# A change to a kernel

A Trainium2 kernel in raw Bass. Each change is traced through the code before it is run; then its result is given, and at the end why.

## The inputs

From the reference program:

~~~python
D_MODEL = 1024
BATCH = 1
SEQ = 512
DEPTH = 2
DEC_BATCH = 8
DEC_SEQ = 8
PAST_LEN = 1024
PAGE_SIZE = 128
N_A = DEPTH // 2
N_B = DEPTH - N_A
A_HEADS = 8
A_DK = 128
A_DV = 128
A_QK = A_HEADS * A_DK
A_VD = A_HEADS * A_DV
QKV_W = 2 * A_QK + A_VD
A_IN = QKV_W + A_VD + 2 * A_HEADS
A_CONV = 4
A_CHUNK = 64
B_HEADS = 8
B_DH = 64
B_VD = 2 * B_DH
B_QD = 2 * B_HEADS * B_DH
B_KVD = B_QD + B_HEADS * B_VD
ROPE_THETA = 10000.0
Q_BLOCK = 128
D_FF = 2816
F_CONV = 3
EPS = 1e-6
kernel_name = 'yoco_gdn_diffattn_convffn_step'
_drawn_inputs = setup_inputs
def setup_inputs(seed: int = 0) -> dict:
    key = jax.random.key(seed)
    ks = iter(jax.random.split(key, 40))
    f32 = jnp.float32
    def nrm(shape, scale):
        return jax.random.normal(next(ks), shape, f32) * scale
    def gain(shape):
        return 1.0 + nrm(shape, 0.02)
    n_pages = PAST_LEN // PAGE_SIZE
    n_used = DEC_BATCH * n_pages
    n_pool = n_used + max(n_used // 4, 1)
    page_table = jax.random.permutation(next(ks), n_pool)[:n_used].reshape(
        DEC_BATCH, n_pages).astype(jnp.int32)
    A = jax.random.uniform(next(ks), (N_A, A_HEADS), f32, 1.0, 16.0)
    dt = jnp.exp(jax.random.uniform(next(ks), (N_A, A_HEADS), f32, math.log(1e-3), math.log(1e-1)))
    return {
        'x_prompt': nrm((BATCH, SEQ, D_MODEL), 1.0),
        'x_sample': nrm((DEC_BATCH, DEC_SEQ, D_MODEL), 1.0),
        'state_delta': nrm((N_A, DEC_BATCH, A_HEADS, A_DK, A_DV), 0.1),
        'state_dconv': nrm((N_A, DEC_BATCH, A_CONV - 1, QKV_W), 1.0),
        'state_fconv': nrm((DEPTH, DEC_BATCH, F_CONV - 1, D_FF), 1.0),
        'cache_k': nrm((n_pool, PAGE_SIZE, 2 * B_HEADS, B_DH), 1.0),
        'cache_v': nrm((n_pool, PAGE_SIZE, B_HEADS, B_VD), 1.0),
        'page_table': page_table,
        'a_norm': gain((N_A, D_MODEL)),
        'a_w_in': nrm((N_A, D_MODEL, A_IN), D_MODEL ** -0.5),
        'a_conv_w': nrm((N_A, A_CONV, QKV_W), A_CONV ** -0.5),
        'a_A_log': jnp.log(A),
        'a_dt_bias': dt + jnp.log(-jnp.expm1(-dt)),
        'a_o_gain': gain((N_A, A_DV)),
        'a_w_out': nrm((N_A, A_VD, D_MODEL), A_VD ** -0.5),
        'kv_norm': gain((D_MODEL,)),
        'w_kv': nrm((D_MODEL, B_KVD), D_MODEL ** -0.5),
        'b_norm': gain((N_B, D_MODEL)),
        'b_w_q': nrm((N_B, D_MODEL, B_QD), D_MODEL ** -0.5),
        'b_lambda': nrm((N_B, 4, B_DH), 0.1),
        'b_subln': gain((N_B, B_VD)),
        'b_w_out': nrm((N_B, B_HEADS * B_VD, D_MODEL), (B_HEADS * B_VD) ** -0.5),
        'f_norm': gain((DEPTH, D_MODEL)),
        'f_w_up': nrm((DEPTH, D_MODEL, 2 * D_FF), D_MODEL ** -0.5),
        'f_conv_w': nrm((DEPTH, F_CONV, D_FF), F_CONV ** -0.5),
        'f_w_down': nrm((DEPTH, D_FF, D_MODEL), D_FF ** -0.5),
        'final_norm': gain((D_MODEL,)),
    }
def setup_inputs(seed=0):
    import zlib
    import numpy as np
    out = dict(_drawn_inputs(seed))
    spreads = {}
    factors = {'a_o_gain': 3.75, 'kv_norm': 2.85, 'b_norm': 5.566, 'b_subln': 6.295, 'final_norm': 2.79}
    for name, (base, spread) in spreads.items():
        noise = np.random.default_rng([zlib.crc32(name.encode()), seed]).standard_normal(out[name].shape)
        drawn = base * np.exp(spread * noise) if base else spread * noise
        out[name] = __import__('jax').numpy.asarray(drawn.astype(out[name].dtype))
    for name, factor in factors.items():
        out[name] = (out[name] * factor).astype(out[name].dtype)
    return out
~~~

## The kernel

This version passes the check below. Parts that the changes do not touch are left out, as marked.

~~~python
from contextlib import ExitStack
import concourse.bass as bass
from concourse import mybir
F32 = mybir.dt.float32
FR = mybir.dt.float32r
I32 = mybir.dt.int32
BF = mybir.dt.bfloat16
ALU = mybir.AluOpType
ACT = mybir.ActivationFunctionType
AX = mybir.AxisListType
P = 128
D = 1024
KB = D // P
SEQ = 512
NS = 8
TS = 8
ST = NS * TS
T = SEQ + ST
# ... lines 19 to 21 left out
H = 8
QKV = 3 * H * P
NQ = QKV // P
A_IN = QKV + H * P + 2 * H
CA = 4
# ... lines 27 to 37 left out
LA = SEQ + CA - 1 + NS * SA
LF = SEQ + CF - 1 + NS * SF
RA = NS * (CA - 1) + CA
# ... lines 41 to 46 left out
C_ID, C_ONE, C_PROMPT, C_SAMPLE = 0, 128, 256, 768
# ... lines 48 to 54 left out
C_END = 2706
O_BASE = 16512
O_HT = 0
O_ACC = O_HT + KB * T
O_SQ = O_ACC + T
O_RB = O_SQ + T
O_C = O_RB + T
# ... lines 62 to 64 left out
O_W = O_NT + 2 * KB * TD
O_R = O_W + 12288
END = 53144
def yoco_step(nc, io):
# ... lines 69 to 75 left out
    with ctx:
# ... lines 77 to 86 left out
        PS = ctx.enter_context(nc.psum_tensor("PS", [P, 8, 512], F32))
# ... lines 88 to 112 left out
        hT = at(O_HT, KB, T)
# ... lines 114 to 116 left out
        acc, sq, rb = at(O_ACC, T), at(O_SQ, T), at(O_RB, T)
        C = at(O_C, C_END)
# ... lines 119 to 121 left out
        def small(*shape):
# ... lines 123 to 129 left out
        gT = small(KB, 6)
        hgT = small(2)
        eps = small(1)
        one = small(1)
        tick = small(1)
        bst, gst = [small(4) for _ in range(2)], [small(4) for _ in range(2)]
        alog, dtb = small(H), small(H)
        beta, gate = small(NT + 1, H), small(NT + 1, H)
        sp1, sp2, sp3 = small(NT + 1, H), small(NT + 1, H), small(NT + 1, H)
        betaS, gateS = small(4), small(4)
        rt = small(NT + 1)
        lamv = at(O_R + 14000, 4, 64)
        lamt = at(O_R + 14256, 2, 64)
        lams = small(2)
        lame = small(2)
        nlam = small(1)
        rowc = small(1)
        gx16 = small(4, 16)
        egS = small(4, 16)
        taps = [small(RA) for _ in range(2)]
        NU = NT * H + 4
        scal = small(8, NU)
        gs_all = [small(8, 4) for _ in range(2)]
        gs = [(v[:, 0, :], v[:, 1:4, :].rearrange("p a b -> p (a b)"), v[:, 4, :], v[:, 5, :], v[:, 6, :], v[:, 7, :])
              for v in gs_all]
        tock = small(1)
        esum, nrm = small(3, NU), small(2 * NU)
        nmx, lsum, rl, cmix = small(4, 2), small(4, 2), small(4, 2), small(4)
        dnm, dl, drl = small(1), small(1), small(1)
        class Slots:
            def __init__(self, off, n, cols, raw=None):
                w = KB * cols
                self.n = n
                if raw is None:
                    raw = off
                else:
                    off -= n * w
                self.raw = [at(raw + i * w, KB, cols) for i in range(n)]
                self.raw2 = [at(raw + i * w, w) for i in range(n)]
# ... lines 169 to 173 left out
        inW = Slots(O_W, 2, P)
        oq = O_W + 6 * KB * P
        qkvT = at(oq, NQ, T)
        oz = oq + NQ * T
        zT = at(oz, H, T)
        o = oz + H * T
        X = at(oq, NT + 1, D)
        rowsG = at(oq + (NT + 1) * D, D)
        rowsH = at(oq + (NT + 2) * D, P)
# ... lines 183 to 189 stand in the diff
        cstA = at(o + 4 * LA, NQ, RA)
        tailA = at(o + 4 * LA + NQ * RA, NQ, TA)
        rowsA = at(o + 4 * LA + NQ * (RA + TA), QKV)
        gB = at(O_NT, 16, 512)
# ... lines 194 to 219 left out
        sel = at(o + KRING * D + 288, ST)
# ... lines 221 to 224 left out
        KTn = at(o, H, ST); o += H * ST
# ... lines 226 to 231 left out
        Pd = at(o, PAST + ST); o += PAST + ST
# ... lines 233 to 235 left out
        ident_b, causal_b, new_b = at_b(O_ACC, P), at_b(O_ACC + 64, P), at_b(O_ACC + 128, NS * ST)
        sqp, sqs = at(O_NT, H, SEQ), at(O_SQ, H, ST)
# ... lines 238 to 240 left out
        ld_c, ld_x, ld_g, ld_ra, ld_sm, ld_pt = (sem(n) for n in (
            "ld_c", "ld_x", "ld_g", "ld_ra", "ld_sm", "ld_pt"))
        ld_in = [sem(f"ld_in{n}") for n in range(2)]
# ... lines 244 to 254 left out
        ct_done, ct_evac = sem("ct_done"), sem("ct_evac")
        xt_done, h_ready = sem("xt_done"), sem("h_ready")
        acc_ready, nrm_mm, rb_ready, n_ready = sem("acc_ready"), sem("nrm_mm"), sem("rb_ready"), sem("n_ready")
        w_g, w_hi, w_lo = sem("w_g"), sem("w_hi"), sem("w_lo")
# ... lines 259 to 263 left out
        sq_ready, sq_used, ab_ev = sem("sq_ready"), sem("sq_used"), sem("ab_ev")
# ... lines 265 to 292 left out
        d_scores = PS.rearrange("p b n -> p (b n)")[:, 4 * 512:4 * 512 + PAST + ST]
# ... lines 294 to 296 left out
        W_IN, W_WO, W_UP, W_KV = 0, [32, 120], [40, 128], 108
# ... lines 298 to 304 left out
        def bc(v, n):
            return v.unsqueeze(2).to_broadcast([v.shape[0], v.shape[1], n])
        def bu(v, n):
            return v.unsqueeze(1).to_broadcast([v.shape[0], n, v.shape[1]])
# ... lines 309 to 341 left out
        block = ctx.enter_context(nc.Block())
        @block.sync
        def _(sp):
            for s, n in ((cm_evac, 2), (siluA, 2), (tailA_done, 2), (up_act, 2), (up_tail, 2), (act_lo, 2), (dn_ev, 4), (d_o, 1),
# ... lines 346 to 369 stand in the diff
            def stream(w, slots, sems, iters, done, base, started=False):
                if not started:
                    first_two(w, slots, sems)
                with sp.Fori(1, iters) as i:
# ... lines 374 to 380 stand in the diff
            sp.wait_ge(gdv[1], NT * len(R_DVE))
            sp.wait_ge(gac[1], NT * len(R_ACT))
            sp.wait_ge(gpl[1], NT * len(R_POOL))
            for u in range(4):
# ... lines 385 to 390 left out
            first_two(w_out, woutA.raw, ld_wo)
# ... lines 392 to 396 left out
            stream(w_out, woutA.raw, ld_wo, 4, w_lo, W_WO[0], True)
            sp.wait_ge(s_out, 16 * 9)
            def ffn(l):
# ... lines 400 to 403 left out
                for j in range(2):
                    for v in range(2):
                        sp.dma_start(upW.raw[2 * j + v], w[:, :, v * FF + j * P:v * FF + (j + 1) * P]
# ... lines 407 to 412 left out
                for p in range(3):
                    b0, nb = FB[p], NB[p]
                    with sp.Fori(0 if p else 1, nb // 2) as i:
                        for j in range(2):
                            for v in range(2):
                                sp.wait_ge(w_lo, 4 * i + (W_UP[l] + TB[p] + 2 * j + v - 3))
                                sp.dma_start(upW.raw[2 * j + v],
                                             w[:, :, bass.ds(v * FF + (b0 + j) * P + 2 * P * i, P)]
                                             ).then_inc(ld_up[2 * j + v], 16)
                    with sp.Fori(0, 2) as i:
                        for m in range(4):
                            sp.wait_ge(w_lo, 4 * i + (W_UP[l] + TB[p] + 2 * nb + m - 3))
                            sp.dma_start(upW.raw[m][:, 0:nb, :], w_down[:, b0:b0 + nb, bass.ds(4 * P * i + m * P, P)]
                                         ).then_inc(ld_up[m], 16)
                if l == 0:
                    for n in range(2):
                        sp.wait_ge(w_lo, W_UP[0] + FT - 2 + 2 * n)
                        sp.dma_start(kvW.raw[n], kvq[n]).then_inc(ld_kv[n], 16)
# ... lines 431 to 436 left out
            def out_kv(n):
                c = n % 2
                for t in range(NT + 1):
                    rows = P if t < NT else ST
                    m = 5 * c + t
                    if n < 2:
                        sp.wait_ge(rope_done, m + 1)
                        src, s = tok[m % 2][0:rows, :], out_k[m % 2]
                        kd, sd = p_k, s_k
                    else:
                        sp.wait_ge(v_done, m + 1)
                        src, s = (Vp[:, t, c * 512:(c + 1) * 512] if t < NT else Vn[0:ST, c * 512:(c + 1) * 512]), out_s
# ... lines 449 to 452 left out
            for n in range(2, 12):
                sp.wait_ge(w_lo, W_KV + n - 1)
                sp.dma_start(kvW.raw[n % 2], kvq[n]).then_inc(ld_kv[n % 2], 16)
                if n % 2 and 3 <= n < 11:
                    out_kv((n - 3) // 2)
            sp.wait_ge(kv_mm, 30)
            sp.wait_ge(kt_tr, 20)
# ... lines 460 to 466 stand in the diff
                    sp.wait_ge(free, count)
                sp.dma_start(slot, cache[bass.ds(idx, 1)].rearrange("a p h d -> p (a h d)")).then_inc(landed, 16)
            def k_page(s, j, dyn):
                page(cache_k, Kr[:, j % KRING], ld_kp[j], bass.ds(NPG * s + j, 1) if dyn else slice(NPG * s + j, NPG * s + j + 1),
# ... lines 471 to 491 left out
            stream(b_w_out[0].rearrange("(k p) n -> p k n", p=P), woutB.raw, ld_wo, 4, w_lo, W_WO[1])
            ffn(1)
            for t in range(NT + 1):
                sp.wait_ge(yt_evac, t + 1)
                rows = P if t < NT else ST
                dst = y_prompt[0, t * P:(t + 1) * P, :] if t < NT else y_sample.rearrange("s t d -> (s t) d")
                sp.dma_start(dst, ytok[t % 2][0:rows, :]).then_inc(out_y[t % 2], 16)
# ... lines 499 to 505 left out
        def _(pe):
            def mm(out, lhsT, rhs, start=True, stop=True):
                return nc.tensor.matmul(out, lhsT, rhs, start=start, stop=stop)
            def tr(out, in_, n=P):
                return nc.tensor.transpose(out, in_, ident[0:n, 0:n])
            pe.wait_ge(ld_c, 16)
            pe.wait_ge(ld_g, 16 * 8)
# ... lines 513 to 522 stand in the diff
                    pe.wait_ge(h_ready, m - 1)
                b = 3 + 2 * (m % 2)
# ... lines 525 to 530 stand in the diff
                return mm(out, wl, h, False, stop)
            def norm(n, bank, whole=True, tokens=None):
                pe.wait_ge(acc_ready, n + 1)
                for h in range(2 if whole else 0):
                    last = mm(PS[:, bank + h, 0:HALF], ones, acc[:, h * HALF:(h + 1) * HALF])
                if tokens is not None:
                    for t in range(NT):
                        mm(PS[:, tokens, t:t + 1], acc[:, t * P:(t + 1) * P], ones[:, 0:1])
                    mm(PS[0:ST, tokens, NT:NT + 1], acc[:, SEQ:T], ones[:, 0:1])
                    last = mm(PS[ST:P, tokens, NT:NT + 1], acc[:, SEQ:T], ones[:, 0:1])
                last.then_inc(nrm_mm, 1)
            def channels3(n2, w, wbase, h, l, base, heads=False, first=0, sums=False):
                with pe.Fori(first, n2) as i:
                    for n in range(2):
                        pe.wait_ge(w_lo, 2 * i + (wbase + n + 1))
# ... lines 546 to 558 left out
            def norm_sums(i, n):
                pe.wait_ge(sq_ready, 2 * i + (KB + n + 1))
                for t in range(NT):
                    mm(PS[:, 4, bass.ds(2 * i + (16 * t + n), 1)] if not isinstance(i, int) else
                       PS[:, 4, 16 * t + 2 * i + n:16 * t + 2 * i + n + 1], sqn[n][:, t * P:(t + 1) * P], ones[:, 0:1])
                mm(PS[:, 6, one_of(i)],
                   sqh[n], ones[:, 0:1], n == 0, n == 1
                   ).then_inc(sq_used, 1)
            def up(l, p):
                with pe.Fori(0, NB[p] // 2) as i:
                    for j in range(2):
# ... lines 570 to 572 left out
                        for v in range(2):
# ... lines 574 to 576 left out
                            pe.wait_ge(w_lo, 4 * i + (W_UP[l] + TB[p] + n + 1))
# ... lines 578 to 585 left out
            def down(l, p):
# ... lines 587 to 594 left out
                with pe.Fori(0, 2) as i:
                    for n in range(4):
# ... lines 597 to 603 left out
                        pe.wait_ge(w_lo, 4 * i + (W_UP[l] + TB[p] + 2 * nb + n + 1))
# ... lines 605 to 612 left out
            pe.wait_ge(h_ready, KB)
            pe.wait_ge(ct_evac, 2)
            pe.wait_ge(ab_x, 1)
            for h in range(2):
                for k in range(KB):
                    last = mm(PS[0:16, h, 0:HALF], wabg[:, k, :], hT[:, k, h * HALF:(h + 1) * HALF],
                              k == 0, k == KB - 1)
            last.then_inc(ab_mm, 1)
            norm(0, 4, True, 6)
            pe.wait_ge(ab_ev, 1)
            for t in range(NT + 1):
# ... lines 624 to 629 stand in the diff
            for n in range(2):
                norm_sums(H - 1, n)
            pe.wait_ge(gates, 1)
            for c, tri, end in ((0, C_PROMPT, ones), (NT * H, C_SAMPLE, C[:, C_SAME:C_SAME + P])):
                v = gateS if c else gate[:, 0:NT, :].rearrange("p a h -> p (a h)")
                n = 4 if c else NT * H
                mm(PS[:, 5, c:c + n], C[:, tri:tri + P], v)
                last = mm(PS[:, 5, NU + c:NU + c + n], end, v)
            last.then_inc(ab_mm, 1)
            channels3(16, inW, W_IN, xh, xl, B_IN, first=H + 1)
# ... lines 640 to 642 left out
            for b in range(NQ):
                last = tr(PS[0:TA, b // 4, (b % 4) * P:(b % 4 + 1) * P], tailA[:, b, :])
            last.then_inc(tr_done, 1)
            pe.wait_ge(tr_evac, 1)
            def delta(groups, it, sample):
                cp = C_SAMPLE if sample else C_PROMPT
# ... lines 649 to 652 left out
                for r, g in turns(groups):
# ... lines 654 to 665 left out
                    if r == 1:
                        mm(PS[:, b[1], :], ones, G[:, GX, :])
                        for u in range(4):
                            tr(bk(2, u), sl(KS, u))
                        for u in range(4):
                            last = tr(bk(3, u), sl(VS, u))
                    elif r == 2:
                        for u in range(4):
                            last = tr(bk(0, u), sl(KH, u))
# ... lines 675 to 679 left out
                    elif r == 4:
                        for u in range(4):
                            tr(bk(0, u), sl(AM_, u))
                        for u in range(4):
                            last = tr(bk(1, u), sl(EE, u))
# ... lines 685 to 786 left out
            def ffn(l):
# ... lines 788 to 791 left out
                last.then_inc(ct_done, 1)
                norm(1 + 2 * l, 4)
                pe.wait_ge(ct_evac, 3 + l)
# ... lines 795 to 807 left out
            def kv_turn(r):
                rows = P if r % 5 < NT else ST
# ... lines 810 to 815 left out
            for n in range(6):
                for h in range(2):
                    pe.wait_ge(w_lo, W_KV + 2 * n + h + 1)
# ... lines 819 to 891 left out
            def d_turn_probs(s):
# ... lines 893 to 895 left out
                tr(PS[0:ST, 6, P:2 * P], Pd[:, PAST:PAST + ST]).then_inc(d_pt, 1)
# ... lines 897 to 960 left out
            for t in range(NT + 1):
                rows = P if t < NT else ST
                if t >= 2:
                    pe.wait_ge(yt_evac, t - 1)
                for k in range(KB):
                    last = tr(PS[0:rows, 2 + 2 * (t % 2) + k // 4, (k % 4) * P:(k % 4 + 1) * P],
                              nT[:, k, t * P:t * P + rows])
                last.then_inc(yt_done, 1)
        @block.vector
        def _(dve):
# ... lines 971 to 973 left out
            def copy(out, in_):
                return V.tensor_copy(out, in_)
# ... lines 976 to 980 left out
            V.memset(one, 1.0).then_inc(eps_set, 1)
            V.memset(padA[0][:, 0:CA - 1], 0.0).then_inc(convA, 1)
            V.memset(padA[1][:, 0:CA - 1], 0.0).then_inc(convA, 1)
            dve.wait_ge(ct_done, 1)
# ... lines 985 to 992 stand in the diff
                    tt(xl[:, k, 0:T], hT[:, k, :], xh_f[:, k, 0:T], ALU.subtract).then_inc(xl_ready, 1)
                else:
                    V.scalar_tensor_tensor(xl[:, k, 0:T], hT[:, k, :], gT[:, k, n:n + 1], xh_f[:, k, 0:T],
                                           ALU.mult, ALU.subtract).then_inc(xl_ready, 1)
# ... lines 997 to 1019 stand in the diff
            link(tt(beta, ab[:, :, 0:H], bc(rt, H), ALU.mult))
            link(tt(sp1, ab[:, :, H:2 * H], bc(rt, H), ALU.mult))
            link(tt(sp1, sp1, bu(dtb, NT + 1), ALU.add))
            V.scalar_tensor_tensor(sp2, sp1, -1.0, sp1, ALU.mult, ALU.max).then_inc(ab_x, 1)
            dve.wait_ge(ab_exp, 1)
            link(V.tensor_scalar(beta, beta, 1.0, None, ALU.add))
            link(V.reciprocal(beta, beta))
            link(V.tensor_scalar(sp1, sp1, 0.0, None, ALU.max))
            link(tt(sp1, sp1, sp2, ALU.add))
            link(V.scalar_tensor_tensor(gate, sp1, -1.0, bu(alog, NT + 1), ALU.mult, ALU.mult))
# ... lines 1030 to 1040 left out
            V.tensor_reduce(lams, lamt, AX.X, ALU.add).then_inc(lam_v, 1)
            dve.wait_ge(lam_e, 1)
            link(V.scalar_tensor_tensor(nlam, lame[:, 1:2], -LAM_INIT, lame[:, 0:1], ALU.add, ALU.subtract))
            V.scalar_tensor_tensor(rowc, C[:, C_MAP + 1:C_MAP + 2], nlam, C[:, C_MAP:C_MAP + 1], ALU.mult,
                                   ALU.add).then_inc(lam_ok, 1)
            def pads(pad, b, taps_):
                r = SEQ - HALF
                tt(pad[:, taps_:taps_ + HALF], PS[:, b, 0:HALF], rb[:, 0:HALF], ALU.mult)
                tt(pad[:, taps_ + HALF:taps_ + SEQ], PS[:, b + 1, 0:r], rb[:, HALF:SEQ], ALU.mult)
                return tt(pad[:, SEQ + taps_:SEQ + taps_ + NS * (taps_ + TS)].rearrange(
                    "p (s x) -> p s x", s=NS)[:, :, taps_:taps_ + TS],
                    PS[:, b + 1, r:HALF].rearrange("p (s x) -> p s x", s=NS),
                    rb[:, SEQ:T].rearrange("p (s x) -> p s x", s=NS), ALU.mult)
            with dve.Fori(0, NQ // 2) as i:
                ch.enter(10 * i)
                for n in range(2):
                    pad, cv, tp = padA[n], cvA[n], taps[n]
                    link(copy(tp, cstA[:, bass.ds(2 * i + n, 1), :].rearrange("p a b -> p (a b)")))
# ... lines 1059 to 1061 left out
                    pads(padA[n], 2 * n, CA - 1).then_inc(cm_evac, 1)
                    w = NS * (CA - 1)
                    link(copy(pad[:, SEQ + CA - 1:LA].rearrange("p (s x) -> p s x", s=NS)[:, :, 0:CA - 1],
# ... lines 1065 to 1067 left out
                    m = LA - CA + 1
                    link(V.tensor_scalar(cv[:, 0:m], pad[:, 0:m], tp[:, w:w + 1], None, ALU.mult))
                    for a in range(1, CA):
                        ins = V.scalar_tensor_tensor(cv[:, 0:m], pad[:, a:a + m], tp[:, w + a:w + a + 1],
                                                     cv[:, 0:m], ALU.mult, ALU.add)
                        if a < CA - 1:
# ... lines 1074 to 1082 left out
            with dve.Fori(0, 4) as i:
                for n in range(2):
                    dve.wait_ge(cm_done, NQ + 2 * i + (n + 1))
                    tt(two(zT[:, bass.ds(2 * i + n, 1), :].rearrange("p a b -> p (a b)")), halves(2 * n),
                       two(rb), ALU.mult).then_inc(cm_evac, 1)
# ... lines 1088 to 1192 left out
            def z_low(m):
                dve.wait_ge(xh_ready, X_Z + m + 1)
                tt(zl[:, m, :], zT[:, m, :], zh_f[:, m, :], ALU.subtract).then_inc(xl_ready, 1)
            def state(u):
                dve.wait_ge(s_upd_mm, u + 1)
                v = SS[:, u].rearrange("p (c a) n -> p c (a n)", c=4)
                tt(v, v, PS[:, 4:8, :], ALU.add).then_inc(s_upd, 1)
# ... lines 1200 to 1202 left out
            for m in range(H):
                dve.wait_ge(hn_rb, m + 1)
                tt(zT[:, m, :], zT[:, m, :], osq[:, m, :], ALU.mult).then_inc(hn_out, 1)
# ... lines 1206 to 1214 left out
            def residual(base, xbase=None, n=None, done=None):
                for m in range(KB):
# ... lines 1217 to 1222 left out
                    tt(two(hT[:, m, :]), halves(banks), two(hT[:, m, :]), ALU.add).then_inc(cm_evac, 1)
# ... lines 1224 to 1268 left out
            def ffn(l):
# ... lines 1270 to 1273 left out
                dve.wait_ge(ct_done, 3 + l)
                copy(cstF.rearrange("p a b -> p (a b)"), PS[:, 6, 0:NF * RF]).then_inc(ct_evac, 1)
                dve.wait_ge(ct_evac, 3 + l)
                dve.wait_ge(rb_ready, 2 + 2 * l)
                for p in range(3):
                    gated(l, p, w, m)
                    base = FT * l + TB[p] + 2 * NB[p]
                    if p < 2:
                        for c in range(KB):
                            dve.wait_ge(ft_done, base + c + 1)
                            tt(two(hT[:, c, :]), halves(2 * (c % 4)), two(hT[:, c, :]), ALU.add).then_inc(dn_ev, 1)
# ... lines 1285 to 1296 left out
            def rope(r, m, t, c):
                rows = P if t < NT else ST
# ... lines 1299 to 1315 left out
                tt(tok[r % 2][0:rows, :], ra[0:rows, :], rbb[0:rows, :], ALU.add).then_inc(rope_done, 1)
# ... lines 1317 to 1327 left out
            def p_mix(p, qt):
# ... lines 1329 to 1334 left out
                V.scalar_tensor_tensor(Am[qt % 2][:, 0:n], Pm[qt % 2][:, 1, 0:n], cmix[:, qt:qt + 1],
                                       Am[qt % 2][:, 0:n], ALU.mult, ALU.add).then_inc(pam, 1)
# ... lines 1337 to 1357 left out
            def d_out(s):
                dve.wait_ge(d_sel, s + 1)
                copy(OT[:, :, SEQ + TS * s:SEQ + TS * (s + 1)], PS[:, 6, ST:2 * ST].rearrange("p (q t) -> p q t", q=H)).then_inc(d_o, 1)
# ... lines 1361 to 1383 left out
            rows = ident.rearrange("p (j r m t) -> p j r m t", j=4, r=2, m=2)
# ... lines 1385 to 1415 left out
            for t in range(NT + 1):
                rows = P if t < NT else ST
# ... lines 1418 to 1420 left out
                copy(two(ytok[t % 2][0:rows, :]), PS[0:rows, 2 + 2 * (t % 2):4 + 2 * (t % 2), :]).then_inc(yt_evac, 1)
        @block.scalar
        def _(act):
# ... lines 1424 to 1426 left out
            def f(out, in_, func, **kw):
                return A.activation(out, in_, func, **kw)
            def copy(out, in_):
                return A.activation(out, in_, ACT.Copy)
            def norm(n, bank, whole=True, tokens=None):
# ... lines 1432 to 1436 left out
                if whole:
                    link(f(two(rb), halves(bank), ACT.Ln, bias=eps, scale=1.0 / D))
# ... lines 1439 to 1442 left out
                if whole:
                    ins = f(rb, rb, ACT.Exp, scale=-0.5)
                ins.then_inc(rb_ready, 1)
            def high(k, n):
                if n is None:
                    copy(xh[:, k, 0:T], hT[:, k, :]).then_inc(xh_ready, 1)
                else:
                    A.activation(xh[:, k, 0:T], hT[:, k, :], ACT.Copy, scale=gT[:, k, n:n + 1]).then_inc(xh_ready, 1)
            def double(base):
                act.wait_ge(xh_ready, base + 8)
# ... lines 1453 to 1474 stand in the diff
            f(sp2, sp2, ACT.Ln, bias=one).then_inc(ab_exp, 1)
            act.wait_ge(lam_v, 1)
            f(lame, lams, ACT.Exp).then_inc(lam_e, 1)
            def silu_block(i, n):
                act.wait_ge(cm_done, 2 * i + (n + 1))
                act.wait_ge(ld_in[n], 16 * i + 32)
                weights(inW, n)
# ... lines 1482 to 1484 left out
                f(blk[:, SEQ:T].rearrange("p (s x) -> p s x", s=NS),
                  cvA[n][:, SEQ + CA - 1:LA].rearrange("p (s x) -> p s x", s=NS)[:, :, 0:TS],
                  ACT.Silu).then_inc(siluA, 1)
                return blk
            with act.Fori(0, H) as i:
                for n in range(2):
                    blk = silu_block(i, n)
                    act.wait_ge(siluA, 2 * i + (n + 3))
                    act.wait_ge(sq_used, 2 * i + (KB + n - 1))
                    copy(tock, eps)
                    f(sqn[n][:, 0:SEQ], blk[:, 0:SEQ], ACT.Square)
                    f(sqh[n][:, n * ST:(n + 1) * ST], blk[:, SEQ:T], ACT.Square).then_inc(sq_ready, 1)
            with act.Fori(H, NQ // 2) as i:
                for n in range(2):
                    silu_block(i, n)
            for m in range(H):
# ... lines 1501 to 1507 left out
                if m < H - 2:
                    act.wait_ge(cm_done, NQ + m + 1)
                    act.wait_ge(ld_in[m % 2], 16 * (NQ // 2 + 1 + m // 2 + 1))
                    weights(inW, m % 2)
                act.wait_ge(cm_evac, NQ + m + 3)
                f(zT[:, m, :], zT[:, m, :], ACT.Silu).then_inc(z_act, 1)
            def delta(groups, it, sample):
# ... lines 1515 to 1526 left out
                for r, g in turns(groups):
                    if r not in R_ACT:
                        continue
# ... lines 1530 to 1575 left out
            for m in range(H):
                f(osq[:, m, :], osq[:, m, :], ACT.Square).then_inc(hn_sq, 1)
# ... lines 1578 to 1583 left out
            for m in range(H):
                act.wait_ge(hn_out, m + 1)
                copy(zh[:, m, :], zT[:, m, :]).then_inc(xh_ready, 1)
# ... lines 1587 to 1626 left out
            def turned(r):
# ... lines 1628 to 1634 left out
                elif r < 10:
                    copy(KTn[:, 4 * c:4 * c + 4, :], src[:, :, 0:ST]).then_inc(kt_ev, 1)
                else:
                    f(QT[:, 4 * c:4 * c + 4, SEQ:T], src[:, :, 0:ST], ACT.Copy, scale=0.125).then_inc(kt_ev, 1)
# ... lines 1639 to 1647 left out
            for n in range(6):
# ... lines 1649 to 1653 left out
                if n in (2, 3):
                    for t in range(NT + 1):
                        rows = P if t < NT else ST
                        act.wait_ge(kv_mm, 5 * n + t + 1)
                        c = slice((n - 2) * 512, (n - 1) * 512)
                        dst = Vp[:, t, c] if t < NT else Vn[0:ST, c]
                        A.activation(dst, PS[0:rows, t, :], ACT.Copy, scale=rt[0:rows, t:t + 1]).then_inc(v_done, 1)
# ... lines 1661 to 1692 left out
            def d_pe_copy(s):
                act.wait_ge(d_pt, s + 1)
                copy(PTd[:, 4:8, :].rearrange("p a b -> p (a b)"), PS[:, 5, :])
                copy(PTd[0:ST, 8, :], PS[0:ST, 6, P:2 * P]).then_inc(d_pe, 1)
            def pair(p, s):
# ... lines 1698 to 1705 left out
                for qt in range(1, NT):
                    if not first and qt == 1:
                        d_pe_copy(s)
                    k_even(p, 2 * qt)
                    p_exp(p, qt)
                    p_turned(p, qt - 1)
                    k_even(p, 2 * qt + 1)
                    if not first and qt < 3:
# ... lines 1714 to 1720 stand in the diff
            d_exp(NS - 1)
            d_pe_copy(NS - 1)
            for m in range(H):
                act.wait_ge(hn_mm, H + m + 1)
# ... lines 1725 to 1746 left out
        def _(pool):
            G_ = nc.gpsimd
            ch = Chain(pool, pool_ch)
            link = ch.link
            def copy(out, in_):
                return G_.tensor_copy(out, in_)
            def mul(out, a, b):
                return G_.tensor_tensor(out, a, b, ALU.mult)
            def take_wait():
                link(mul(tick, eps, eps))
            def squares(n, loop, ready, base):
                pool.wait_ge(ready, base + 1)
                link(G_.memset(acc, 0.0))
                if not loop:
                    for m in range(KB):
                        pool.wait_ge(ready, base + m + 1)
                        link(mul(sq, hT[:, m, :], hT[:, m, :]))
                        link(G_.tensor_tensor(acc, acc, sq, ALU.add))
                else:
                    with pool.Fori(0, KB) as m:
# ... lines 1767 to 1769 left out
                        v = hT[:, bass.ds(m, 1), :].rearrange("p a b -> p (a b)")
                        link(mul(sq, v, v))
                        link(G_.tensor_tensor(acc, acc, sq, ALU.add))
                        ch.leave(3, KB)
                pool.sem_inc(acc_ready, 1)
            def low(w, n, idx):
                pool.wait_ge(w_hi, idx + 1)
                G_.tensor_tensor(w.lo2[n], w.raw2[n], w.hi_f[n], ALU.subtract).then_inc(w_lo, 1)
            def out_product(l, w):
                for m in range(KB):
                    if m < KB - 2:
                        low(w, m % 2, W_WO[l] + m + 2)
                    pool.wait_ge(cm_evac, B_WO[l] + m + 3)
                    if m == 0:
                        link(G_.memset(acc, 0.0))
                    link(mul(sq, hT[:, m, :], hT[:, m, :]))
# ... lines 1786 to 1795 stand in the diff
            pool.sem_inc(acc_ready, 1)
            with pool.Fori(0, NQ // 2) as i:
                ch.enter(2 * i)
                for n in range(2):
                    pool.wait_ge(w_hi, 2 * i + (n + 3))
                    G_.tensor_tensor(inW.lo2[n], inW.raw2[n], inW.hi_f[n], ALU.subtract).then_inc(w_lo, 1)
# ... lines 1802 to 1804 left out
                    copy(dst[:, 0:CA - 1], padA[n][:, SEQ:SEQ + CA - 1])
                    copy(dst[:, CA - 1:TA].rearrange("p (s x) -> p s x", s=NS),
                         padA[n][:, SEQ + CA - 1:LA].rearrange("p (s x) -> p s x", s=NS)[:, :, TS:SA]
                         ).then_inc(tailA_done, 1)
                ch.leave(2, NQ // 2)
            for m in range(H - 2):
                low(inW, m % 2, NQ + m + 2)
            def delta(groups, it, sample):
                cp = C_SAMPLE if sample else C_PROMPT
                M = [C[:, cp + P * n:cp + P * (n + 1)] for n in range(4)]
# ... lines 1815 to 1831 left out
                for r in R_POOL:
                    for g in groups:
# ... lines 1834 to 1847 left out
                        elif r == 14:
                            pool.wait_ge(gdv[g], len(R_DVE) * it + upto(R_DVE, 14))
                            Sg = S[:, 4 * g:4 * g + 4, :]
                            if sample:
                                pool.sem_inc(gpl[g], 1)
                                continue
# ... lines 1854 to 1882 left out
            def ffn(l):
# ... lines 1884 to 1886 left out
                def refill(i, n, t):
                    pool.wait_ge(w_hi, 4 * i + (W_UP[l] + t + n + 5))
                    G_.tensor_tensor(upW.lo2[n], upW.raw2[n], upW.hi_f[n], ALU.subtract).then_inc(w_lo, 1)
                for p in range(3):
                    with pool.Fori(0, NB[p] // 2) as i:
                        ch.enter(2 * i)
                        for n in range(2):
# ... lines 1894 to 1905 left out
                            mul(v, v, rb[:, SEQ:T].rearrange("p (s x) -> p s x", s=NS)).then_inc(up_scl, 1)
# ... lines 1907 to 1919 left out
            copy(causal_b, C[:, C_CAUSAL:C_CAUSAL + P]).then_inc(b_masks, 1)
            copy(new_b, C[:, C_NEW:C_NEW + NS * ST]).then_inc(b_masks, 1)
# ... lines 1922 to 1942 left out
            for m in range(1, H, 2):
                pool.wait_ge(o_hi, m + 1)
                G_.tensor_tensor(ol[:, m, 0:SEQ], OT[:, m, 0:SEQ], oh_f[:, m, 0:SEQ], ALU.subtract).then_inc(o_loP, 1)
# ... lines 1946 to 2001 left out
~~~

## The check

Each version is built for the chip and then run in the instruction-level simulator with its race detector on. The run must end, and the outputs must be finite and agree with the reference within bounds. A version can fail by a data race, a semaphore race, a deadlock, NaN or inf, wrong values, a read of memory that it has not written, or a refusal by the build. The simulator fills memory that was never written with NaN and refuses most reads of bytes that still belong to an earlier tile.

## Change 1, to the kernel above

~~~diff
--- before.py
+++ after.py
@@ -183,7 +183,7 @@
         rowsI = at(oq + 6400, QKV)
         wab, wabg = at(oq + 9600, KB, 16), at(oq + 9728, KB, 16)
         abT = at(oq + 6400, TD)
-        sqb, sqn = [sq, rb], [sq, acc]
+        sqb, sqn = [zT[:, k, :] for k in range(KB)], [sq, acc]
         sqh = [at(O_S + n * P, P) for n in range(2)]
         padA = [at(o + n * LA, LA) for n in range(2)]
         cvA = [at(o + 2 * LA + n * LA, LA) for n in range(2)]
@@ -346,24 +346,18 @@
                          (o_out[0], 1), (o_out[1], 1), (psc, 4), (pex, 4), (pam, 4), (pat, 4), (pae, 4), (ppv, 4), (poe, 4)):
                 sp.sem_inc(s, n)
             with nc.allow_non_contiguous_dma(reason="small rows"):
-                sp.dma_start(C, consts).then_inc(ld_c, 16)
+                sp.dma_start(C[:, 0:C_PROMPT], consts[:, 0:C_PROMPT]).then_inc(ld_c, 16)
                 sp.dma_start(X[:, 0:NT, :], x_prompt[0].rearrange("(t p) d -> p t d", p=P)).then_inc(ld_x, 16)
                 sp.dma_start(X[0:ST, NT, :], x_sample.rearrange("s t d -> (s t) d")).then_inc(ld_x, 16)
-                for r, v in enumerate((a_norm[0:1], f_norm[0:1], kv_norm.unsqueeze(0), b_norm[0:1], f_norm[1:2],
-                                       final_norm.unsqueeze(0))):
-                    sp.dma_start(rowsG[r:r + 1, :], v).then_inc(ld_g, 16)
-                sp.dma_start(rowsH[0:1, :], a_o_gain[0:1]).then_inc(ld_g, 16)
-                sp.dma_start(rowsH[1:2, :], b_subln[0:1]).then_inc(ld_g, 16)
-                n = NS * (CA - 1)
-                sp.dma_start(rowsI[0:n, :], state_dconv[0].rearrange("s r c -> (s r) c")).then_inc(ld_ra, 16)
-                sp.dma_start(rowsI[n:RA, :], a_conv_w[0]).then_inc(ld_ra, 16)
-                sp.dma_start(alog, a_A_log[0:1].to_broadcast([P, H])).then_inc(ld_sm, 16)
-                sp.dma_start(dtb, a_dt_bias[0:1].to_broadcast([P, H])).then_inc(ld_sm, 16)
+                w_in = a_w_in[0].rearrange("(k p) n -> p k n", p=P)
+                for n in range(2):
+                    sp.dma_start(inW.raw[n], w_in[:, :, n * P:(n + 1) * P]).then_inc(ld_in[n], 16)
+                sp.dma_start(C[:, C_PROMPT:C_END], consts[:, C_PROMPT:C_END]).then_inc(ld_c, 16)
+                sp.dma_start(alog, a_A_log[0:1].to_broadcast([P, H])).then_inc(ld_pt, 16)
+                sp.dma_start(dtb, a_dt_bias[0:1].to_broadcast([P, H])).then_inc(ld_pt, 16)
                 sp.dma_start(lamv.rearrange("p a b -> p (a b)"),
-                             b_lambda.rearrange("n a b -> n (a b)").to_broadcast([P, 256])).then_inc(ld_sm, 16)
+                             b_lambda.rearrange("n a b -> n (a b)").to_broadcast([P, 256])).then_inc(ld_pt, 16)
                 sp.dma_start(pages[:, :], page_table.rearrange("(a s) n -> a (s n)", a=1)).then_inc(ld_pt, 16)
-                w_in = a_w_in[0].rearrange("(k p) n -> p k n", p=P)
-                sp.dma_start(wab, w_in[:, :, A_IN - 2 * H:A_IN]).then_inc(ld_sm, 16)
             def first_two(w, slots, sems):
                 for n in range(2):
                     sp.dma_start(slots[n], w[:, :, n * P:(n + 1) * P]).then_inc(sems[n], 16)
@@ -374,7 +368,7 @@
                     for n in range(2):
                         sp.wait_ge(done, base + 2 * i + (n - 1))
                         sp.dma_start(slots[n], w[:, :, bass.ds(2 * P * i + n * P, P)]).then_inc(sems[n], 16)
-            stream(w_in, inW.raw, ld_in, 16, w_lo, W_IN)
+            stream(w_in, inW.raw, ld_in, 16, w_lo, W_IN, True)
             sp.wait_ge(tr_evac, 1)
             sp.dma_start(p_dconv[0, 0], rowsA[0:CA - 1, :]).then_inc(out_rows, 16)
             sp.dma_start(s_dconv[0].rearrange("s r c -> (s r) c"), rowsA[CA - 1:TA, :]).then_inc(out_rows, 16)
@@ -460,7 +454,7 @@
             sp.wait_ge(out_k[0], 16 * 5)
             sp.wait_ge(out_k[1], 16 * 5)
             sp.wait_ge(out_rows, 16 * 4)
-            sp.wait_ge(ld_pt, 16)
+            sp.wait_ge(ld_pt, 16 * 4)
             def page(cache, slot, landed, n, free=None, count=None):
                 idx = sp.value_load(pages[0:1, n], min_val=0, max_val=cache_k.shape[0] - 1)
                 if free is not None:
@@ -513,10 +507,6 @@
             for m in range(KB):
                 tr(PS[:, 0, 6 * m:6 * m + 6], rowsG[0:6, m * P:(m + 1) * P], 6)
             tr(PS[:, 0, 48:50], rowsH[0:2, 0:P], 2).then_inc(ct_done, 1)
-            pe.wait_ge(ld_ra, 32)
-            for b in range(NQ):
-                last = tr(PS[:, 1 + b // 12, RA * (b % 12):RA * (b % 12 + 1)], rowsI[0:RA, b * P:(b + 1) * P], RA)
-            last.then_inc(ct_done, 1)
             pe.wait_ge(ld_x, 32)
             for m in range(KB):
                 if m >= 2:
@@ -525,6 +515,13 @@
                 for t in range(NT):
                     tr(PS[:, b, t * P:(t + 1) * P], X[:, t, m * P:(m + 1) * P])
                 tr(PS[:, b + 1, 0:ST], X[0:ST, NT, m * P:(m + 1) * P], ST).then_inc(xt_done, 1)
+                if m < 2:
+                    continue
+                if m == 2:
+                    pe.wait_ge(ld_ra, 32)
+                for c in range(4 * (m - 2), 4 * (m - 1)):
+                    last = tr(PS[:, 1 + c // 12, RA * (c % 12):RA * (c % 12 + 1)], rowsI[0:RA, c * P:(c + 1) * P], RA)
+            last.then_inc(ct_done, 1)
             def mm3(out, wh, wl, h, l, start, stop):
                 mm(out, wh, h, start, False)
                 mm(out, wh, l, False, False)
@@ -624,6 +621,7 @@
                 last = tr(PS[:, 7, 16 * t:16 * t + 16], abT[0:16, t * P:(t + 1) * P], 16)
             last.then_inc(ab_mm, 1)
             pe.wait_ge(xl_ready, X_A + 8)
+            pe.wait_ge(ld_c, 32)
             channels3(1, inW, W_IN, xh, xl, B_IN)
             channels3(H, inW, W_IN, xh, xl, B_IN, first=1, sums=True)
             channels3(H + 1, inW, W_IN, xh, xl, B_IN, first=H)
@@ -985,8 +983,6 @@
             copy(gT.rearrange("p a b -> p (a b)"), PS[:, 0, 0:48]).then_inc(ct_evac, 1)
             link(copy(hgT, PS[:, 0, 48:50]))
             link(V.tensor_scalar(hgT[:, 1:2], hgT[:, 1:2], 1.0 - LAM_INIT, None, ALU.mult))
-            dve.wait_ge(ct_done, 2)
-            copy(cstA[:, :, :].rearrange("p (a b) c -> p a (b c)", a=2), PS[:, 1:3, 0:12 * RA]).then_inc(ct_evac, 1)
             def low(k, base, n):
                 dve.wait_ge(xh_ready, base + k + 1)
                 if n is None:
@@ -997,23 +993,25 @@
             def double(base):
                 dve.wait_ge(xl_ready, base + 8)
                 copy(xl[:, :, T:TD], xl_f[:, :, SEQ:T]).then_inc(dup, 1)
-            dve.wait_ge(ld_sm, 16 * 4)
-            dve.wait_ge(ct_evac, 2)
+            dve.wait_ge(ld_sm, 16)
+            dve.wait_ge(ct_evac, 1)
             tt(wabg, wab, bc(gT[:, :, 0], 16), ALU.mult).then_inc(ab_x, 1)
             for m in range(KB):
                 b = 3 + 2 * (m % 2)
                 dve.wait_ge(xt_done, m + 1)
-                copy(hT[:, m, 0:SEQ], PS[:, b, 0:SEQ])
-                copy(hT[:, m, SEQ:T], PS[:, b + 1, 0:ST]).then_inc(h_ready, 1)
+                copy(hT[:, m, :], PS[:, b:b + 2, :].rearrange("p a n -> p (a n)")[:, 0:T]).then_inc(h_ready, 1)
                 if m:
                     low(m - 1, X_A, 0)
             low(KB - 1, X_A, 0)
+            dve.wait_ge(ct_done, 2)
+            copy(cstA[:, :, :].rearrange("p (a b) c -> p a (b c)", a=2), PS[:, 1:3, 0:12 * RA]).then_inc(ct_evac, 1)
             def norm(n, dst, wait_rb):
                 dve.wait_ge(rb_ready, wait_rb)
                 for k in range(KB):
                     V.scalar_tensor_tensor(dst[:, k, 0:T], hT[:, k, :], gT[:, k, n:n + 1], rb, ALU.mult,
                                            ALU.mult).then_inc(n_ready, 1)
-            dve.wait_ge(ld_sm, 16 * 4)
+            dve.wait_ge(ld_pt, 16 * 4)
+            dve.wait_ge(ld_c, 32)
             dve.wait_ge(ab_mm, 2)
             ab = PS[:, 7, 0:16 * (NT + 1)].rearrange("p (t c) -> p t c", c=16)
             dve.wait_ge(rb_ready, 1)
@@ -1453,22 +1451,30 @@
                 copy(xh[:, :, T:TD], xh_f[:, :, SEQ:T]).then_inc(dup, 1)
             def weights(w, n):
                 copy(w.hi2[n], w.raw2[n]).then_inc(w_hi, 1)
-            for n in range(2):
-                act.wait_ge(ld_in[n], 16)
-                weights(inW, n)
+            with nc.allow_non_contiguous_dma(reason="small rows"):
+                for r, v in enumerate((a_norm[0:1], f_norm[0:1], kv_norm.unsqueeze(0), b_norm[0:1], f_norm[1:2],
+                                       final_norm.unsqueeze(0))):
+                    act.dma_start(rowsG[r:r + 1, :], v).then_inc(ld_g, 16)
+                act.dma_start(rowsH[0:1, :], a_o_gain[0:1]).then_inc(ld_g, 16)
+                act.dma_start(rowsH[1:2, :], b_subln[0:1]).then_inc(ld_g, 16)
+                act.dma_start(wab, a_w_in[0].rearrange("(k p) n -> p k n", p=P)[:, :, A_IN - 2 * H:A_IN]).then_inc(ld_sm, 16)
+                n = NS * (CA - 1)
+                act.dma_start(rowsI[0:n, :], state_dconv[0].rearrange("s r c -> (s r) c")).then_inc(ld_ra, 16)
+                act.dma_start(rowsI[n:RA, :], a_conv_w[0]).then_inc(ld_ra, 16)
             act.wait_ge(ct_evac, 1)
             for k in range(KB):
+                if k in (2, 3):
+                    act.wait_ge(ld_in[k - 2], 16)
+                    weights(inW, k - 2)
                 act.wait_ge(h_ready, k + 1)
                 high(k, 0)
-                if k >= 2:
-                    act.wait_ge(sq_used, k - 1)
                 f(sqb[k % 2], hT[:, k, :], ACT.Square).then_inc(sq_ready, 1)
             act.wait_ge(ab_mm, 1)
             copy(two(abT[0:16, 0:T]), PS[0:16, 0:2, 0:HALF])
             copy(abT[0:16, T:TD], PS[0:16, 1, HALF - ST:HALF]).then_inc(ab_ev, 1)
             norm(0, 4, True, 6)
             act.wait_ge(ab_x, 2)
-            act.wait_ge(ld_sm, 16 * 4)
+            act.wait_ge(ld_pt, 16 * 4)
             link(f(beta, beta, ACT.Exp, scale=-1.0))
             link(f(sp2, sp2, ACT.Exp, scale=-1.0))
             link(f(alog, alog, ACT.Exp))
@@ -1714,7 +1720,7 @@
                         for j in range(4 * qt - 4, 4 * qt):
                             v_page(p, j)
                 p_turned(p, NT - 1)
-            act.wait_ge(ld_pt, 16)
+            act.wait_ge(ld_pt, 16 * 4)
             pair(0, None)
             for p in range(1, H):
                 pair(p, p - 1)
@@ -1786,10 +1792,10 @@
                     link(G_.tensor_tensor(acc, acc, sq, ALU.add))
                 pool.sem_inc(acc_ready, 1)
             pool.wait_ge(eps_set, 1)
-            for n in range(2):
-                low(inW, n, W_IN + n)
             link(G_.memset(acc, 0.0))
             for m in range(KB):
+                if m in (2, 3):
+                    low(inW, m - 2, W_IN + m - 2)
                 pool.wait_ge(sq_ready, m + 1)
                 G_.tensor_tensor(acc, acc, sqb[m % 2], ALU.add).then_inc(sq_used, 1)
                 pool.wait_ge(sq_used, m + 1)
~~~

### Trace

1. The diff in order.
   - `sqb` becomes eight `zT[:, k, :]` views; it was `[sq, rb]`.
   - SP: the constants load splits into `C[:, 0:256]` and `C[:, 256:2706]`, both on `ld_c`. The `inW` first loads move up. `alog`, `dtb` and `lamv` move to `ld_pt`. Gains, `wab` and `rowsI` loads leave SP.
   - `stream(..., True)` skips `first_two`. The SP wait on `ld_pt` becomes 64.
   - PE: the `rowsI` transposes (banks 1, 2) interleave with the `X` transposes (banks 3 to 6). A wait on `ld_c` at 32 is added.
   - DVE: the `cstA` copy moves after the `hT` loop. `ld_sm` wait becomes 16 and `ct_evac` wait 1. One copy spans two banks. New waits on `ld_pt` at 64 and `ld_c` at 32.
   - ACT: DMAs for gains, `wab` and `rowsI` are issued here. `weights` moves to k = 2, 3. `act.wait_ge(sq_used, k - 1)` is removed. `ld_pt` waits become 64.
   - Pool: `low` moves to m = 2, 3.

2. Space of the new `sqb`. `oz = oq + 24*576 = oq + 13824`. `X` covers oq to oq+5120, `rowsG` to 6144, `rowsH` 6144 to 6272, `rowsI` 6400 to 9472, `wab`/`wabg` to 9856. `zT` overlaps none of these. The view `[P, 576]` is legal for ACT output and Pool input in SBUF. The z products come much later. The placement closes.

3. Which views are used? ACT writes `f(sqb[k % 2], hT[:, k, :], ACT.Square).then_inc(sq_ready, 1)` and Pool reads `G_.tensor_tensor(acc, acc, sqb[m % 2], ALU.add).then_inc(sq_used, 1)`. The index is still modulo 2, so only `zT[:, 0]` and `zT[:, 1]` are used: k = 0, 2, 4, 6 share one and k = 1, 3, 5, 7 the other. Six of the eight views stay idle.

4. Does anything hold ACT at k = 2 until Pool has read at m = 0? Before, `sq_used >= 1` did. Now ACT at k = 2 waits on `ld_in[0] >= 16` and `h_ready >= 3`. `h_ready` comes from DVE, which waits on `xt_done >= 3` and on `xh_ready` in `low`. `xt_done` comes from PE, which waits on `h_ready` and `ld_ra`. None of these chains includes a Pool increment. Pool's increments here are `sq_used` and `w_lo`; ACT waits on neither in this loop.

5. Same question for the last trip, k = 7. ACT waits on `h_ready >= 8`. Pool may still be at m = 5 reading `zT[:, 1]`. The next `sq_used` wait on ACT is in the silu loop, `2 * i + (KB + n - 1)`, value 7 at i = 0, n = 0, after every square here. So six overwrites (k = 2 to 7) are unordered with Pool reads. Pool also waits at m = 2 and 3 for `w_hi` and runs an eight-by-128-column subtract there, which makes it later still. This is a write-after-read race, and a late read would also take the wrong square.

6. `ld_c`. SP issues the first load with 16, then two `X` loads and two weight loads, then the second with 16 and no wait between. PE's first wait is `pe.wait_ge(ld_c, 16)`. The Trainium skill (DMA: Bandwidth & Descriptors) says that engines finish independently and that two DMAs in flight on one semaphore can fill each other's count. So value 16 can in principle be a mix of both. This is a semaphore race on the chip's rules; whether the detector treats one queue's loads as ordered is not shown. Waits at 32 are full totals and sound.

7. Other shared counters. `ld_pt` gets `alog`, `dtb`, `lamv`, pages: 4 × 16 = 64, and each shown wait is 64. `ld_sm` gets only `wab`: 16, waited at 16. `ld_g` gets 8 × 16 and PE waits 128. `ld_ra` totals 32, waited at 32. `ld_in[n]` gets 16 once before the stream, which starts at i = 1, so `16 * i + 32` in `silu_block` still counts right.

8. PE interleave. At m = 2 to 7, c runs 4(m-2) to 4(m-1)-1, so 0 to 23, all blocks. Banks are 1 + c // 12, so 1 and 2, while DVE reads banks 3 to 6. Bank 0 is read for `gT` alone. The following matmul into banks 0 and 1 waits on `ct_evac >= 2`, which follows the `cstA` copy. Could this cycle? PE gives the second `ct_done` after m = 7, needing `h_ready >= 6`; DVE reaches the copy after all eight `xt_done`, which do not wait for `ct_evac`. There is no cycle.

9. The wide copy: `PS[:, b:b + 2, :]` flattened, columns 0 to 575, gives bank b columns 0 to 511 and bank b+1 columns 0 to 63. That matches what PE wrote. `abT` overlaps `rowsI`, but ACT writes it after `ab_mm >= 1`, which follows `ct_evac >= 2`. `wabg` needs `gT`, ordered by `ct_evac >= 1`, and `wab` by `ld_sm`.

10. Weights: Pool's `low` at m = 2 needs `w_hi >= 1`. ACT supplies it at k = 2 before the square for k = 2, so no deadlock. The DVE mask and PE mask reads come behind `ld_c >= 32`.

11. Weighing. The `zT[:, 0]` overwrite at k = 2 against Pool's read at m = 0 has no ordering on any schedule, so a happens-before detector should name it: a data race. The `ld_c` wait at 16 comes earlier on the chip and is a rival as a semaphore race, though the first load is small and issued well ahead. The forecast is the data race, with the semaphore race second.

Verdict before the run: it fails with a data race (chance of passing: 4 in 100).

### Result

The version failed with a semaphore race.

~~~text
SemaphoreRace: SP (I-223) increments semaphore 100:ld_c from 16 to 32 and is not ordered after PE (I-1504)'s wait for it >= 16, which can be met by SP (I-218) (incremented it to 16) and also by this update: on hardware the wait may pass after either.
~~~

## Trying a fix

Step 6 found it: I-218 loads `C[:, 0:C_PROMPT]`, I-223 `C[:, C_PROMPT:C_END]`, both on semaphore 100, `ld_c`; I-1504 is `pe.wait_ge(ld_c, 16)`. The later load needs its own counter. Steps 3 to 5 found a second fault: `sqb` needs all eight views indexed.

~~~diff
--- before.py
+++ after.py
@@ -239,6 +239,6 @@
         ATm = [at(O_S + n * 512, 512) for n in range(2)]
         ytok = [at(O_R + n * D, D) for n in range(2)]
-        ld_c, ld_x, ld_g, ld_ra, ld_sm, ld_pt = (sem(n) for n in (
-            "ld_c", "ld_x", "ld_g", "ld_ra", "ld_sm", "ld_pt"))
+        ld_c, ld_masks, ld_x, ld_g, ld_ra, ld_sm, ld_pt = (sem(n) for n in (
+            "ld_c", "ld_masks", "ld_x", "ld_g", "ld_ra", "ld_sm", "ld_pt"))
         ld_in = [sem(f"ld_in{n}") for n in range(2)]
         ld_wo = [sem(f"ld_wo{n}") for n in range(2)]
@@ -353,5 +353,5 @@
                 for n in range(2):
                     sp.dma_start(inW.raw[n], w_in[:, :, n * P:(n + 1) * P]).then_inc(ld_in[n], 16)
-                sp.dma_start(C[:, C_PROMPT:C_END], consts[:, C_PROMPT:C_END]).then_inc(ld_c, 16)
+                sp.dma_start(C[:, C_PROMPT:C_END], consts[:, C_PROMPT:C_END]).then_inc(ld_masks, 16)
                 sp.dma_start(alog, a_A_log[0:1].to_broadcast([P, H])).then_inc(ld_pt, 16)
                 sp.dma_start(dtb, a_dt_bias[0:1].to_broadcast([P, H])).then_inc(ld_pt, 16)
@@ -622,5 +622,5 @@
             last.then_inc(ab_mm, 1)
             pe.wait_ge(xl_ready, X_A + 8)
-            pe.wait_ge(ld_c, 32)
+            pe.wait_ge(ld_masks, 16)
             channels3(1, inW, W_IN, xh, xl, B_IN)
             channels3(H, inW, W_IN, xh, xl, B_IN, first=1, sums=True)
@@ -1012,5 +1012,5 @@
                                            ALU.mult).then_inc(n_ready, 1)
             dve.wait_ge(ld_pt, 16 * 4)
-            dve.wait_ge(ld_c, 32)
+            dve.wait_ge(ld_masks, 16)
             dve.wait_ge(ab_mm, 2)
             ab = PS[:, 7, 0:16 * (NT + 1)].rearrange("p (t c) -> p t c", c=16)
@@ -1469,5 +1469,5 @@
                 act.wait_ge(h_ready, k + 1)
                 high(k, 0)
-                f(sqb[k % 2], hT[:, k, :], ACT.Square).then_inc(sq_ready, 1)
+                f(sqb[k], hT[:, k, :], ACT.Square).then_inc(sq_ready, 1)
             act.wait_ge(ab_mm, 1)
             copy(two(abT[0:16, 0:T]), PS[0:16, 0:2, 0:HALF])
@@ -1798,5 +1798,5 @@
                     low(inW, m - 2, W_IN + m - 2)
                 pool.wait_ge(sq_ready, m + 1)
-                G_.tensor_tensor(acc, acc, sqb[m % 2], ALU.add).then_inc(sq_used, 1)
+                G_.tensor_tensor(acc, acc, sqb[m], ALU.add).then_inc(sq_used, 1)
                 pool.wait_ge(sq_used, m + 1)
             pool.sem_inc(acc_ready, 1)
~~~

Each constants load now has a counter whose only total is 16. Each square has its own 576 columns of `zT`, all inside its 4608 columns and clear of `X`, `rowsI`, `wabg` and `padA`. The `sq_used` counts stay as they were, so the silu waits from 7 still hold. The remaining risks are one more semaphore and a left-out reader or alias that no printed wait orders. A pass is likely. Chance of passing: 85 in 100.

The patched version passed the check.

The run confirms that the version passes with both faults mended together; neither hunk was run alone, and nothing was run on a chip. The separate counter and the eight views cure the two faults and add no wait. The patch gives up one more semaphore, `ld_masks`, and keeps the split load, the ACT loads and the removal of ACT's wait on `sq_used` in the squares loop.

## Why change 1 failed

A wait for a count that a later increment could also help to meet is safe against it only if that increment is ordered after the wait, or after the increments that the wait counted. The Trainium skill's page on DMA gives the reason: engines finish separately, and two DMAs in flight on one semaphore can fill each other's count. Before the change a single load raised `ld_c`, so its one total was the value waited for.

A chip could be harmed: completions of the second part may lift the count before the first has landed, and the first transposes, whose `ident` likely lies in that first part, could read it too early.

The second fault has its own rule: a buffer that is written again needs an order after its last read. ACT's removed wait on `sq_used` gave that order while two buffers alternated. With one view per square nothing is overwritten in the loop, so no wait is needed.

The trace in hindsight. Step 6 found the fault, but step 11 ranked it second. It excused it with "the first load is small and issued well ahead", which is timing and not an order, and step 6 left open "whether the detector treats one queue's loads as ordered". Being issued on one queue orders nothing across the DMA engines over which a load may be spread. PE meets `pe.wait_ge(ld_c, 16)` before its first transpose, ahead of any square, step 11 itself says that this wait "comes earlier on the chip", and SP issues both loads with no wait between, so the report, which came at the second load's increment, could well come before one on the squares.

The finding of a race in steps 4 and 5 holds by the printed code, but no run reported it: the first run stopped at the semaphore race, and the patched version had already mended both. Step 4's words "None of these chains includes a Pool increment" hold for the printed waits. Step 11's "on any schedule" speaks of missing order, not of a collision seen. The counts in step 7, 64 for `ld_pt` and 16 for `ld_sm`, hold.

Step 8's "Bank 0 is read for `gT` alone" is false, since `link(copy(hgT, PS[:, 0, 48:50]))` reads it too. That read also comes before the `cstA` copy on DVE, so the step's conclusion stands.

To carry over. When one DMA is split into two on the same semaphore, or a further DMA is put on it, look for a remaining wait on the first one's count that the second could also help to meet: unless the second is issued only after that wait, or after the first has completed, it is a semaphore race, however early the first was issued.
